# A change to a kernel

A Trainium2 kernel in Tile for eight cores. Each change is traced through the code before it is run; then its result is given, and at the end why.

## The inputs

From the reference program:

~~~python
D_MODEL = 1024
BATCH = 1
SEQ = 512
DEPTH = 2
GRID_W = 64
CTX_LEN = 256
ROPE_BASE = 10000.0
EPS = 1e-6
NEG = -1e30
N_MOD = 9
D_GROUP = D_MODEL // 4
MLA_HEADS = 4
MLA_NOPE = 64
MLA_ROPE = 32
MLA_V = 64
MLA_Q_RANK = 192
MLA_KV_RANK = 128
SC_WIDTH = D_GROUP
SC_K = 3
WA_HEADS = 4
WA_KV_HEADS = 2
WA_HEAD_DIM = 64
WINDOW = 128
BLOCK = 128
CF_WIDTH = D_GROUP
CF_K = 31
D_FF = 2816
IN_SIZES = (MLA_Q_RANK, MLA_KV_RANK, MLA_ROPE, 3 * SC_WIDTH,
            WA_HEADS * WA_HEAD_DIM, 2 * WA_KV_HEADS * WA_HEAD_DIM, 2 * CF_WIDTH)
D_IN = sum(IN_SIZES)
D_MIX = MLA_HEADS * MLA_V + SC_WIDTH + WA_HEADS * WA_HEAD_DIM + CF_WIDTH
kernel_name = "hybrid_parallel_group_dit_block"
_drawn_inputs = setup_float32
def setup_float32(seed: int = 0) -> dict:
    key = jax.random.key(0)
    ks = iter(jax.random.split(key, 40))
    f32 = jnp.float32
    def nrm(shape, scale):
        return jax.random.normal(next(ks), shape, f32) * scale
    def gain(shape):
        return 1.0 + 0.05 * jax.random.normal(next(ks), shape, f32)
    L, D = DEPTH, D_MODEL
    return {
        "x": nrm((BATCH, SEQ, D), 1.0),
        "c": nrm((BATCH, D), 1.0),
        "ctx": nrm((BATCH, CTX_LEN, D), 1.0),
        "c_ctx": nrm((D,), 1.0),
        "w_mod": nrm((L, D, N_MOD * D), D ** -0.5),
        "b_mod": nrm((L, N_MOD * D), 0.02),
        "g_ffn1": gain((L, D)),
        "w1_gate": nrm((L, D, D_FF), D ** -0.5),
        "w1_up": nrm((L, D, D_FF), D ** -0.5),
        "w1_down": nrm((L, D_FF, D), D_FF ** -0.5),
        "g_mix": gain((L, D)),
        "w_in": nrm((L, D, D_IN), D ** -0.5),
        "g_mla_q": gain((L, MLA_Q_RANK)),
        "w_mla_uq": nrm((L, MLA_Q_RANK, MLA_HEADS * (MLA_NOPE + MLA_ROPE)), MLA_Q_RANK ** -0.5),
        "g_mla_kv": gain((L, MLA_KV_RANK)),
        "w_mla_ukv": nrm((L, MLA_KV_RANK, MLA_HEADS * (MLA_NOPE + MLA_V)), MLA_KV_RANK ** -0.5),
        "w_sc_conv": nrm((L, SC_K, SC_WIDTH), SC_K ** -0.5),
        "wa_sink": nrm((L, WA_HEADS), 0.5),
        "w_cf_conv": nrm((L, CF_K, CF_WIDTH), CF_K ** -0.5),
        "b_cf_conv": nrm((L, CF_WIDTH), 0.02),
        "g_cf_ln": gain((L, CF_WIDTH)),
        "b_cf_ln": nrm((L, CF_WIDTH), 0.02),
        "w_out": nrm((L, D_MIX, D), D_MIX ** -0.5),
        "g_ffn2": gain((L, D)),
        "w2_gate": nrm((L, D, D_FF), D ** -0.5),
        "w2_up": nrm((L, D, D_FF), D ** -0.5),
        "w2_down": nrm((L, D_FF, D), D_FF ** -0.5),
        "g_final": gain((D,)),
    }
def setup_float32(seed=0):
    import zlib
    import numpy as np
    out = dict(_drawn_inputs(seed))
    spreads = {}
    factors = {'g_mla_q': 8.0,
     'g_mla_kv': 7.487,
     'wa_sink': 64.0,
     'b_cf_conv': 8.0,
     'g_cf_ln': 4.287,
     'b_cf_ln': 8.0}
    for name, (base, spread) in spreads.items():
        noise = np.random.default_rng([zlib.crc32(name.encode()), seed]).standard_normal(out[name].shape)
        drawn = base * np.exp(spread * noise) if base else spread * noise
        out[name] = __import__('jax').numpy.asarray(drawn.astype(out[name].dtype))
    for name, factor in factors.items():
        out[name] = (out[name] * factor).astype(out[name].dtype)
    return out
def setup_inputs():
    return {k: jnp.asarray(v).astype(jnp.bfloat16) for k, v in setup_float32(0).items()}
~~~

## The kernel

This version passes the check below. Parts that the changes do not touch are left out, as marked.

~~~python
import ml_dtypes
import numpy as np
import concourse.bass as bass
from concourse import mybir
F32 = mybir.dt.float32
BF = mybir.dt.bfloat16
F16 = mybir.dt.float16
I32 = mybir.dt.int32
AF = mybir.ActivationFunctionType
OP = mybir.AluOpType
AX = mybir.AxisListType
SH8 = ("core_a", "core_b", "hbm")
GROUP = [list(range(8))]
P = 128
# ... lines 15 to 24 left out
def _rope(d, npart):
    inv = 10000.0 ** (-np.arange(0, d // 2, 2, dtype=np.float32) / np.float32(d // 2))
    nf = d // 4
    cos = np.zeros((8, npart, 64), np.float32)
    sin = np.zeros((8, npart, 64), np.float32)
    perm = np.zeros((P, P), np.float32)
    for p in range(npart):
# ... lines 32 to 36 left out
        for r in range(8):
            pos = np.full(64, r, np.float32) if e < d // 2 else np.arange(64, dtype=np.float32)
            a = (pos * f).astype(np.float32)
            cos[r, p] = np.cos(a)
            sin[r, p] = np.sin(a) * (-1.0 if first else 1.0)
# ... lines 42 to 45 left out
        self.W = 5 * n
class Half:
    def __init__(self, name, v, h, ex, rc, part):
# ... lines 49 to 64 stand in the diff
        c = Coro(prio, gen)
        c.eng, c.need = eng, need
        self.fired.append((c, 0.0))
    def settle(self, end):
        for what, delay in self.fired:
            if isinstance(what, Coro):
                what.ready = end
                self.live.append(what)
            else:
                self.events[what] = end + delay
        del self.fired[:]
    def run(self):
        self.settle(0.0)
        del self.steps[:]
# ... lines 79 to 91 stand in the diff
            del self.steps[:]
            try:
# ... lines 94 to 114 stand in the diff
    def __getattr__(self, name):
        fn, key, model = getattr(self.eng, name), self.key, self.model
        def call(out, *a, **k):
            src = a[0] if a and hasattr(a[0], "shape") else out
            n = int(np.prod((src if name.startswith("reduce") or name == "tensor_reduce" else out).shape[1:]))
            if key == "S":
                dur = 0.07 + n * 0.00083 + (0.1 if "bias" in k else 0.0)
            elif key == "G":
                dur = 0.1 + n * 0.0024
            else:
                dur = 0.07 + n * 0.00104
            model.cost(key, dur)
            return fn(out, *a, **k)
        return call
def kernel(tc, ins, outs):
    nc = tc.nc
    T = nc.tensor
    model = Model()
    V, S, G = (Timed(e, k, model) for e, k in ((nc.vector, "V"), (nc.scalar, "S"), (nc.gpsimd, "G")))
    fire, spawn = model.fire, model.spawn
# ... lines 135 to 137 left out
    tabs_np = np.stack([cM, sM, cW, sW], axis=2).reshape(8 * P, 4 * 64)
    mask_np = np.zeros((8, 2, P, 512), np.float32)
    kp = np.arange(512)
    for r in range(8):
        for hf in range(2):
            for row in range(P):
                q = r * 64 + hf * 32 + row % 32
                mask_np[r, hf, row] = np.where(np.abs(kp - q) <= 128, 0.0, -1e30)
    tabs_d = nc.inline_tensor(tabs_np, name="rope_tabs")
    mask_d = nc.inline_tensor(mask_np.transpose(0, 2, 1, 3).reshape(8 * P, 1024).astype(bf), name="win_mask")
    cst_np = np.zeros((P, 6, P), np.float32)
    cst_np[:, 0] = np.eye(P)
# ... lines 150 to 154 left out
    L = Stream("L", 64, 0)
    C = Stream("C", 32, 1)
    with tc.sbuf_pool(name="const", bufs=1) as cp, tc.sbuf_pool(name="wts", bufs=1) as wp, \
# ... lines 158 to 160 left out
        def ps(dt=F32):
            model.banks += 1
            return pp.tile([P, 512 if dt == F32 else 1024], dt, tag="ps", name="ps")
        def sb(shape, dt, tag, bufs=2):
            return kp_.tile(shape, dt, tag=tag, name=tag, bufs=bufs)
        latest = [None]
        ORDER = mybir.DependencyInfo(mybir.DependencyClass.NoSync, mybir.DependencyReason.SCHED_ONLY)
        def mm(out, lhsT, rhs, start, stop):
            latest[0] = T.matmul(out, lhsT, rhs, start=start, stop=stop, skip_group_check=True).ins.name
            model.cost("T", max(0.0266, int(np.prod(rhs.shape[1:])) * 0.000513))
        def warm(k):
            for _ in range(k):
                T.matmul(scratch[:, 0:256], identb, cstf[:, 0:256], start=True, stop=True, skip_group_check=True)
        model.warm = warm
        def tr(out, in_, ident):
            T.transpose(out, in_, ident)
            model.cost("T", 0.066)
        def rel(n=1):
            model.banks -= n
        pid_sp = nc.sync.partition_id()
# ... lines 181 to 186 left out
        cst = cp.tile([P, 6, P], BF, name="cst")
        cstf = cst[:].rearrange("p a b -> p (a b)")
        identb = cst[:, 0, :]
        ones = cst[:, 1, :]
        ones64 = cst[:, 2, :]
        xt = {}
        for st, src in ((L, "x"), (C, "ctx")):
            t = sb([P, 2, 8, 64], F16, "vc_L" if st is L else "vt_L", 1)[:].rearrange("p a b c -> p (a b c)").bitcast(BF)
            xt[st.name] = t
        nc.sync.dma_start(out=xt["L"][:64, 0:1024], in_=ins["x"][0, :, :])
        nc.scalar.dma_start(out=cstf[:, 0:2 * P], in_=cst_d[:, 0:2 * P])
        last = []
# ... lines 199 to 204 stand in the diff
        def sdma(out, in_, **kw):
            tc.add_manual_dep(nc.sync.dma_start(out=out, in_=in_, **kw).ins, last[-1].name, ORDER)
        sent = []
        def exchange(stream, out, src, **how):
            with tc.collective(replica_groups=GROUP, shared_outs=[out], sems=1, stream=stream) as cc:
                (rv,) = cc.sems
                inc = cc.remote_dma_broadcast_einops(out, src, remote_sem=rv, **how)
                cc.wait_inc(rv, inc, acquire=[out])
            if sent:
                tc.add_manual_dep(cc.last_trigger.ins, sent[-1].name, ORDER)
# ... lines 215 to 225 stand in the diff
        def load_va(l, e):
            ra = cp.tile([96, P], BF, name=f"ra{l}")
            e(out=ra[0:72, :], in_=ins["b_mod"][l].rearrange("(a p) -> a p", p=P))
            for k, nm in enumerate(("g_ffn1", "g_mix", "g_ffn2")):
                e(out=ra[72 + 8 * k:80 + 8 * k, :], in_=ins[nm][l].rearrange("(a p) -> a p", p=P))
            raw["a", l] = ra
        def load_vb(l, e):
            rb = cp.tile([85, P], BF, name=f"rb{l}")
            G.memset(rb[:], 0.0)
            e(out=rb[0:62, :], in_=ins["w_cf_conv"][l].rearrange("k (t p) -> (k t) p", p=P))
            e(out=rb[62:68, :], in_=ins["w_sc_conv"][l].rearrange("k (t p) -> (k t) p", p=P))
            for k, nm in enumerate(("b_cf_conv", "g_cf_ln", "b_cf_ln")):
                e(out=rb[68 + 2 * k:70 + 2 * k, :], in_=ins[nm][l].rearrange("(t p) -> t p", p=P))
            e(out=rb[74:75, :], in_=ins["g_mla_kv"][l:l + 1, :])
            e(out=rb[75:76, :], in_=ins["g_mla_q"][l:l + 1, 0:128])
            e(out=rb[76:77, 0:64], in_=ins["g_mla_q"][l:l + 1, 128:192])
            if l == 1:
                e(out=rb[77:85, :], in_=ins["g_final"].rearrange("(a p) -> a p", p=P))
            raw["b", l] = rb
        def make_vec(k, l):
            n = 96 if k == "a" else 85
            pt = ps(dt=BF)
            tr(pt[:, 0:n], raw[k, l][:, :], identb[0:n, 0:n])
            v = cp.tile([P, n], F32, name=f"v{k}{l}")
            V.tensor_copy(v[:], pt[:, 0:n])
            rel()
            (vA if k == "a" else vB)[l] = v
        load_va(0, nc.gpsimd.dma_start)
# ... lines 254 to 259 left out
        ident16 = cp.tile([P, P], F16, name="ident16")
        perm16 = cp.tile([P, 2, P], F16, name="perm16")
        tabs = cp.tile([P, 4, 64], F32, name="tabs")
        mask = cp.tile([P, 2, 512], BF, name="mask")
        def sigmoid(out, x):
            m = out.shape[0]
            S.activation(out, x, AF.Relu, bias=k44[0:m])
            S.activation(out, out, AF.Exp, scale=-1.0)
            S.activation(out, out, AF.Ln, scale=float(np.exp(np.float32(44.0))), bias=kone[0:m])
            S.activation(out, out, AF.Exp, scale=-1.0)
        def rsqrt(src, w, scale, tag):
            a = sb([P, w], F32, tag, 1)[:]
            S.activation(a, src, AF.Ln, scale=scale, bias=keps[:])
# ... lines 273 to 281 left out
        def mod_mm(l, a, b):
            k = b - a
            pm = ps()
            for i in range(k):
                mm(pm[:, 4 * i:4 * i + 4], big[:, (a + i) * P:(a + i + 1) * P], cs16[:], True, True)
            v = pm[:, 0:4 * k].rearrange("p (a b) -> p a b", b=4)
            lo = sb([P, 24, 2], F32, "modlo", 1)
            S.copy(lo[:, 0:k, :], v[:, :, 2:4])
            mine = sb([P, 24, 2], F32, "modmine", 2)
# ... lines 291 to 298 stand in the diff
            base = a // 8
            red = sb([P, 24, 2], F32, "modred", 1)
            V.tensor_reduce(red[:].rearrange("p a b -> p (a b)"), every[:].rearrange("p r f -> p f r"), AX.X, OP.add)
            V.tensor_tensor(mods[l][:, a:b, :], red[:], vA[l][:, a:b].unsqueeze(2).to_broadcast([P, k, 2]), OP.add)
            A = cp.tile([P, 8, 2], F32, name=f"A{l}_{base}")
# ... lines 304 to 307 left out
            if base != 3:
                Gx = cp.tile([P, 8, 2], F32, name=f"G{l}_{base}")
# ... lines 310 to 312 left out
            fire("mod", l, base, delay=0.8)
# ... lines 314 to 316 left out
        ffw, mixw = {}, {}
        def load_gu(l, w):
            wg = wp.tile([P, 8, 352], BF, tag="wg", name="wg", bufs=2)
            wu = wp.tile([P, 8, 352], BF, tag="wu", name="wu", bufs=2)
            for t, nm in ((wg, "gate"), (wu, "up")):
                src = ins[f"w{w}_{nm}"][l].rearrange("(c p) f -> p c f", p=P)
# ... lines 323 to 336 stand in the diff
            for b in ((1184, 1248), (1248, 1184)):
                wdma(out=wi[:, :, b[0]:b[0] + 64], in_=src[:, :, b[1]:b[1] + 64])
# ... lines 339 to 345 stand in the diff
            wdma(out=wuq[:, 0, :], in_=ins["w_mla_uq"][l, 0:128, :])
            wdma(out=wuq[0:64, 1, :], in_=ins["w_mla_uq"][l, 128:192, :])
            wukv = wp.tile([P, 512], BF, tag="wukv", name="wukv", bufs=1)
            wdma(out=wukv[:], in_=ins["w_mla_ukv"][l])
            sink = wp.tile([P, 1], BF, tag="sink", name="sink", bufs=1)
# ... lines 351 to 357 stand in the diff
            wdma(out=wo[:, 2:4, :], in_=w[256:512].rearrange("(c p) f -> p c f", p=P))
            wdma(out=wo[:, 6:8, :], in_=w[768:1024].rearrange("(c p) f -> p c f", p=P))
            wdma(out=wo[:, 0:2, :], in_=w[0:256].rearrange("(c p) f -> p c f", p=P))
            for kv in range(2):
# ... lines 362 to 367 stand in the diff
            V.tensor_copy(wkr[:].rearrange("p c (a b) -> p c a b", a=4),
                          wi[:, :, 320:352].unsqueeze(2).to_broadcast([P, 8, 4, 32]))
            mixw[l]["wkr"] = wkr
            fire("wi", l)
        def prep_abs(l):
            m = mixw[l]
            wuq, wukv = m["wuq"], m["wukv"]
            sinkf = wp.tile([P, 1], F32, tag="sinkf", name="sinkf", bufs=1)
            V.tensor_copy(sinkf[:], m["sinkb"][:])
            wvc = wp.tile([P, 4, 64], BF, tag="wvc", name="wvc", bufs=1)
            V.tensor_copy(wvc[:], wukv[:].rearrange("p (h s d) -> p h s d", h=4, s=2)[:, :, 1, :])
            wqT = wp.tile([64, 4, 256], BF, tag="wqT", name="wqT", bufs=1)
            wkT = wp.tile([64, 4, P], BF, tag="wkT", name="wkT", bufs=1)
            pt = ps(dt=BF)
            for h in range(4):
                for k in range(2):
                    tr(pt[0:64, h * 256 + k * P:h * 256 + (k + 1) * P], wuq[:, k, h * 96:h * 96 + 64], identb)
            S.copy(wqT[:], pt[0:64, 0:1024].rearrange("p (h r) -> p h r", h=4))
            pt = ps(dt=BF)
            for h in range(4):
                tr(pt[0:64, h * P:(h + 1) * P], wukv[:, h * P:h * P + 64], identb)
            S.copy(wkT[:], pt[0:64, 0:512].rearrange("p (h r) -> p h r", h=4))
            rel(2)
            yield "T1"
            wab = wp.tile([P, 2, 2, 4, P], F16, tag="wab", name="wab", bufs=1)
            wqr = wp.tile([P, 2, 4, 32], F16, tag="wqr", name="wqr", bufs=1)
            for k in range(2):
                gq = vB[l][:, 75 + k:76 + k]
                pa = ps()
                for h in range(4):
                    mm(pa[:, h * P:(h + 1) * P], wqT[:, h, k * P:(k + 1) * P], wkT[:, h, :], True, True)
                pav = pa[:, :].rearrange("p (h c) -> p h c", h=4)
                S.activation(wab[:, 0, k], pav, AF.Copy, scale=gq)
                V.scalar_tensor_tensor(wab[:, 1, k], pav, gq, wab[:, 0, k], OP.mult, OP.subtract)
                V.tensor_scalar(wqr[:, k], wuq[:, k, :].rearrange("p (h e) -> p h e", h=4)[:, :, 64:96], gq, None, OP.mult)
                rel()
# ... lines 404 to 410 stand in the diff
                g = G.tensor_tensor(dg[:, k:k + 2, :], identb.unsqueeze(1).to_broadcast([P, 2, P]),
                                vB[l][:, k:k + 2].unsqueeze(2).to_broadcast([P, 2, P]), OP.mult)
                tc.add_manual_dep(g.ins, latest[0], ORDER)
                yield "G"
            fire("dg", l)
# ... lines 416 to 419 left out
        L.h = cp.tile([P, 8, 64], F32, name="h_L")
        C.h = cp.tile([P, 8, 32], F32, name="h_C")
        L.gath = rcL[:, 0:8 * L.W].rearrange("p (r f) -> p r f", r=8)
        C.gath = rcC[:, :, 0:C.W]
        for st in (L, C):
            st.edge = cp.tile([P, 10, 64], F16, name="edge_" + st.name)
            G.memset(st.edge[:, 0, :], 0.0)
            G.memset(st.edge[:, 9, :], 0.0)
# ... lines 428 to 434 left out
        for i in range(2):
            part = cp.tile([P, 8, 8, 32], F16, name=f"part_L{i}")
            halves.append(Half(f"L{i}", 0, L.h[:, :, 32 * i:32 * i + 32],
                               exL[:, 2048 * i:2048 * i + 2048].rearrange("p (r f) -> p r f", r=8),
                               rcL[:, 2048 * i:2048 * i + 2048].rearrange("p (r f) -> p r f", r=8), part[:]))
        part = cp.tile([P, 8, 8, 32], F16, name="part_C")
        HC = Half("C", 1, C.h[:], exC[:], rcC[:], part[:])
        def load_h(st):
            pt = ps(dt=BF)
            for c in range(8):
                tr(pt[:, c * st.n:(c + 1) * st.n], xt[st.name][: st.n, c * P:(c + 1) * P], identb[: st.n, : st.n])
# ... lines 446 to 461 left out
        def normed(hs, A, *key):
            t = []
            def pre():
                t.append(times(hs.h, A, hs.name))
                fire("hA", hs.name, *key)
                return
                yield
            spawn(hs.prio, pre(), "V")
            r = yield from norm_r(hs.h, 32, hs.name)
            yield "V", 0.0, (("hA", hs.name) + key,)
            return t[0], r.unsqueeze(1).to_broadcast([P, 8, 32])
        def pre_mix(hs, st, hf, l):
            yield "S", 0.0, (("mod", l, 3),)
            q = slice(32 * hf, 32 * hf + 32)
            A, B, _ = coef(l, 3, hs.v)
            t, r = yield from normed(hs, A, l, 3)
            V.tensor_tensor(t, t, r, OP.mult)
            V.tensor_tensor(st.yh[:, :, q], t, B.to_broadcast([P, 8, 32]), OP.add)
            fire("yh", hs.name, l)
# ... lines 481 to 483 left out
            fire("yl", hs.name, l)
        def resid(h, src, Gv, tag):
            V.tensor_tensor(h, h, src if Gv is None else times(src, Gv, tag), OP.add)
        def ffn(st, l, w):
            base = 0 if w == 1 else 6
            prio = st.prio
            y = sb([P, 8, 32], F16, "y_" + st.name, 1)
            if (l, w) == (0, 1):
                yield "S"
                r = yield from norm_r(st.h, 32, st.name)
                yield "V"
                t = times(st.h, r.unsqueeze(1), st.name)
                yield "V", 0.0, (("mod", l, base),)
                A, B, Gv = coef(l, base, st.v)
                V.tensor_tensor(t, t, A.to_broadcast([P, 8, 32]), OP.mult)
            else:
                yield "S", 0.0, (("mod", l, base),)
                A, B, Gv = coef(l, base, st.v)
# ... lines 502 to 509 stand in the diff
            def post(f, fm, pg, pu):
                t = sb([P, 256], F32, "fa", 4)[0:fm]
                sigmoid(t, pg[0:fm, 0:256])
# ... lines 513 to 516 left out
                V.tensor_tensor(hid[0:fm, f, :], t, pu[0][0:fm, 0:256], OP.mult)
                rel()
                fire("hid", f, *key)
            for f in range(3):
                fm = FT[f]
                pg = ps()
                for c in range(8):
                    mm(pg[0:fm, 0:256].rearrange("p (r t) -> p r t", t=32), wg[:, c, f * P:f * P + fm],
                       st.ex[:, :, c * 32:(c + 1) * 32], c == 0, c == 7)
                pu = []
                spawn(prio, post(f, fm, pg, pu), "S")
                yield "T1"
                pu.append(ps())
                for c in range(8):
                    mm(pu[0][0:fm, 0:256].rearrange("p (r t) -> p r t", t=32), wu[:, c, f * P:f * P + fm],
                       st.ex[:, :, c * 32:(c + 1) * 32], c == 0, c == 7)
                fire("u", f, *key)
                yield "T1", 0.0, ((("d", l, w), ("hid", 0) + key, ("hid", 1) + key, ("hid", 2) + key) if f == 2 else ())
            wd = ffw[l, w][2]
            def evac(j, pd, eng):
                o = st.part[:, :, j, :]
                i_ = pd[:, 256 * (j % 2):256 * (j % 2) + 256].rearrange("p (r t) -> p r t", r=8)
                if eng == "V":
# ... lines 540 to 544 left out
                fire("pt", j, *key)
                return
                yield
            for j in range(0, 8, 2):
                pd = ps()
                for i in range(2):
                    for f in range(3):
                        fm = FT[f]
                        mm(pd[:, 256 * i:256 * i + 256], wd[0:fm, f, (j + i) * P:(j + i + 1) * P], hid[0:fm, f, :], f == 0, f == 2)
                spawn(prio, evac(j, pd, "S"), "S")
# ... lines 555 to 565 stand in the diff
            yield "V"
            resid(st.h, psum[:, 0:256].rearrange("p (c t) -> p c t", c=8), None, st.name)
            rel()
# ... lines 569 to 571 left out
        def mix_in(st, l):
            n, v, prio = st.n, st.v, st.prio
            nm = st.name
            full = not (v == 1 and l == 1)
            lat = v == 0
            hn = ("L0", "L1") if lat else ("C",)
            yield "T1", 0.0, (("wi", l),) + tuple(("yh", k, l) for k in hn)
            m = mixw[l]
            wi, wkr = m["wi"], m["wkr"]
# ... lines 581 to 584 left out
            def cols(a):
                return lambda c: wi[:, c, a:a + P]
            pX = ps()
            pay = sb([P, st.W], F16, "pay_" + nm, 1)
            X = pX[:, 0:8 * n].rearrange("p (a t) -> p a t", t=n)
            pL = []
            def latents():
                X = pL[0][:, 0:3 * n].rearrange("p (a t) -> p a t", t=n)
                sq = sb([P, 3, n], BF, "lsq" + nm, 1)
                S.activation(sq[:, 2], X[:, 2], AF.Square, scale=128 ** -0.5)
                if full:
                    S.activation(sq[:, 0:2], X[:, 0:2], AF.Square, scale=192 ** -0.5)
                yield "T1"
# ... lines 598 to 675 left out
            if full:
                for hl in range(2):
                    proj(X[:, 4 + hl], cols(1120 + hl * P))
            def keys_part():
                if lat:
                    z16 = sb([P, 4, n], F16, "z16", 1)
                    S.copy(z16[:], X[:, 3:7])
                    S.copy(pay[:, 4 * n:5 * n], X[:, 7])
                    rel()
                    yield "T1"
                    pr = ps()
                    R = pr[:, 0:4 * n].rearrange("p (a t) -> p a t", t=n)
                    mm(R[:, 0], perm16[:, 0, :], z16[:, 0], True, True)
                    mm(R[:, 1:4], perm16[:, 1, :], z16[:, 1:4], True, True)
                    yield "V"
                    t1, t2 = (sb([P, 256], F32, "fa", 4)[:].rearrange("p (a t) -> p a t", a=4) for _ in range(2))
                    V.tensor_tensor(t1[:, 0], z16[:, 0], tabs[:, 0, :], OP.mult)
                    V.tensor_tensor(t1[:, 1:4], z16[:, 1:4], tabs[:, 2:3, :].to_broadcast([P, 3, n]), OP.mult)
                    V.tensor_tensor(t2[:, 0], R[:, 0], tabs[:, 1, :], OP.mult)
                    V.tensor_tensor(t2[:, 1:4], R[:, 1:4], tabs[:, 3:4, :].to_broadcast([P, 3, n]), OP.mult)
                    V.tensor_tensor(pay[:, 2 * n:4 * n].rearrange("p (a t) -> p a t", a=2), t1[:, 0:4:3], t2[:, 0:4:3], OP.add)
                    rel()
                else:
                    S.copy(pay[:, 2 * n:4 * n].rearrange("p (a t) -> p a t", a=2), X[:, 3:7:3])
                    S.copy(pay[:, 4 * n:5 * n], X[:, 7])
                fire("pay", 0, nm, l)
# ... lines 702 to 704 left out
                yield "V" if lat else "S"
                for hl in range(2):
                    for kv in range(2):
                        h = kv * 2 + hl
                        pr_ = slice(64 * kv, 64 * kv + 64)
                        if lat:
                            V.tensor_tensor(st.qblk[pr_, :, h, :], blk(t1[pr_, 1 + hl]), blk(t2[pr_, 1 + hl]), OP.add)
                        else:
                            S.copy(st.qblk[pr_, :, h, :], blk(X[pr_, 4 + hl]))
                if not lat:
                    rel()
                fire("qw", nm, l)
# ... lines 717 to 724 stand in the diff
            yield "T1"
            pZ = ps()
            Z = pZ[:, 0:4 * n].rearrange("p (a t) -> p a t", t=n)
            for i in range(4):
                proj(Z[:, i], cols(1632 + i * P))
                if i < 3:
                    yield "T"
            edge = sb([P, 2, 2, 16], F16, "edge" + nm, 1)
            def gate():
# ... lines 734 to 738 left out
                yield "G"
                G.tensor_copy(edge[:, :, 0, 0:15], st.upad[:, :, 15:30])
                G.tensor_copy(edge[:, :, 1, 0:15], st.upad[:, :, n:n + 15])
                fire("edge", nm, l)
            spawn(prio + 0.3, gate(), "S")
            yield "T1"
            pY = ps()
            Y = pY[:, 0:6 * n].rearrange("p (a t) -> p a t", t=n)
            for i in (2, 3, 4, 5, 0, 1):
# ... lines 748 to 753 stand in the diff
            st.bg = sb([P, 2, n], F32, "bg_" + nm, 1)
            S.copy(st.bg[:], Y[:, 0:2])
            yield "V"
            V.tensor_tensor(st.tpad[:, :, 1:n + 1], cg[:], Y[:, 4:6], OP.mult)
            rel()
# ... lines 759 to 766 stand in the diff
            yield "V", 0.0, (("gath", st.name, l),)
            if st is L:
                vc = sb([P, 2, 8, n], F16, "vc_L", 1)[:]
            else:
                vc = sb([P, 256], F32, "fa", 4)[:].bitcast(F16).rearrange("p (s r t) -> p s r t", s=2, r=8)
            V.tensor_copy(vc[:, 0], st.gath[:, :, 0:n])
            V.tensor_copy(vc[:, 1], st.gath[:, :, 4 * n:5 * n])
            vf = vc.rearrange("p s r t -> p (s r t)")
            yield "T1"
            pt = ps(dt=F16)
            for b in range(2 * nb):
                tr(pt[:, b * P:(b + 1) * P], vf[:, b * P:(b + 1) * P], ident16[:])
# ... lines 779 to 783 left out
            fire("vt", st.name, l)
        def convs(st, l):
            n = st.n
            nm = st.name
            yield "G", 0.0, (("halo", nm, l), ("dg", l))
            def e(i):
                return st.edge[:, bass.ds(pid_g + i, 1), :].rearrange("p o (a s k) -> p (o a) s k", a=2, s=2)
            G.tensor_copy(st.upad[:, :, 0:15], e(0)[:, :, 1, 0:15])
            G.tensor_copy(st.upad[:, :, 15 + n:30 + n], e(2)[:, :, 0, 0:15])
            G.tensor_copy(st.tpad[:, :, 0:1], e(0)[:, :, 1, 15:16])
            G.tensor_copy(st.tpad[:, :, n + 1:n + 2], e(2)[:, :, 0, 15:16])
            yield "T1"
# ... lines 796 to 798 left out
            for t in range(2):
                for k in range(31):
                    if k % 8 == 7:
                        yield "T"
# ... lines 803 to 843 left out
        def attn(st, l, hf, kind):
# ... lines 845 to 879 left out
            nmx = sb([P, 1], F32, tag + "nm", 1)
# ... lines 881 to 885 left out
                V.tensor_tensor(nmx[:], nmx[:], m["nsink"][:], OP.min)
# ... lines 887 to 905 left out
            yield "T1"
            pt = ps(dt=F16)
            for b in range(o // P):
                tr(pt[:, b * P:(b + 1) * P], p[:, b * P:(b + 1) * P], ident16[:])
# ... lines 910 to 915 left out
            yield "T1", 0.0, tuple(("vt", s.name, l) for s in srcs)
# ... lines 917 to 920 left out
            if not mla:
# ... lines 922 to 926 left out
                fire("att", nm, l, hf, kind)
# ... lines 928 to 932 left out
            yield "T1"
# ... lines 934 to 940 left out
                pr_ = slice(64 * hh, 64 * hh + 64)
                S.copy(mix[pr_, 0:2, q], pvv[pr_, :, hh, :])
            rel()
# ... lines 944 to 950 stand in the diff
            O = po[:, 0:256].rearrange("p (j t) -> p j t", t=32)
            order = (2, 3, 6, 7, 4, 5, 0, 1)
            for j in range(8):
                for i, c in enumerate(order):
                    mm(O[:, j], mixw[l]["wo"][:, c, j * P:(j + 1) * P], st.mix[:, c, q], i == 0, i == 7)
# ... lines 956 to 958 left out
            fire("mo", half.name, l)
        def final(half, hf):
            yield "S"
            t, r = yield from normed(half, vB[1][:, 77:85].unsqueeze(2), 2, 0)
            yo = sb([P, 8, 32], BF, "y_" + half.name, 1)
            V.tensor_tensor(yo[:], t, r, OP.mult)
            yield "T2"
            row = slice(32 * hf, 32 * hf + 32)
            for k, cp_ in enumerate((V.tensor_copy, S.copy)):
                pt = ps(dt=BF)
                for c in range(4):
                    tr(pt[0:32, c * P:(c + 1) * P], yo[:, 4 * k + c, :], identb)
                cp_(ot[row, 512 * k:512 * k + 512], pt[0:32, 0:512])
            rel(2)
            yield "P", 0.0, (("a2a", "L1", 1, 2),)
            gather(half.name, og[row], ot[row])
            dst = outs[0][0].rearrange("(r h t) d -> h t r d", h=2, t=32)[hf]
# ... lines 976 to 979 left out
        def half_stream(i):
# ... lines 981 to 983 left out
            for l in range(2):
                yield from ffn(hs, l, 1)
                yield from pre_mix(hs, L, i, l)
                yield from mix_out(L, hs, i, l)
                yield from ffn(hs, l, 2)
            if og is None:
                og_ = wp.tile([P, 8, 1024], BF, tag="wo", name="og", bufs=1)
                og = og_[0:64]
                ot = wp.tile([P, 3, 1024], BF, tag="wd", name="wd", bufs=2)[:, 0, :]
            yield from final(hs, i)
        def ctx_stream():
# ... lines 995 to 1007 stand in the diff
        def lat_mix():
            for l in range(2):
                yield "P", 0.0, (("yh", "L0", l),)
                L.mix = sb([P, 8, 64], F16, "mix_L", 1)
                yield from mix_in(L, l)
        def chain(*gens):
            for g in gens:
                yield from g
        def nsink(l):
            t = wp.tile([P, 1], F32, tag="nsink", name="nsink", bufs=1)
            V.tensor_scalar(t[:], mixw[l]["sink"][:], -1.0, None, OP.mult)
# ... lines 1019 to 1092 stand in the diff
            (3, chain(values(L, 0), values(L, 1))),
            (4, chain(attn(L, 0, 0, "a"), attn(L, 1, 0, "a"))),
            (5, chain(attn(L, 0, 0, "w"), attn(L, 1, 0, "w"))),
            (6, chain(convs(L, 0), convs(L, 1))),
            (7, chain(attn(L, 0, 1, "a"), attn(L, 1, 1, "a"))),
            (8, chain(attn(L, 0, 1, "w"), attn(L, 1, 1, "w"))),
            (9, chain(values(C, 0), values(C, 1))),
            (HC, ctx_stream()),
# ... lines 1101 to 1107 stand in the diff
        with tc.manual_schedule(engines={E.PE, E.Activation, E.DVE}):
            model.run()
~~~

## The check

Each version is built for the chip and then run in the instruction-level simulator with its race detector on. The run must end, and the outputs must be finite and agree with the reference within bounds. A version can fail by a data race, a semaphore race, a deadlock, NaN or inf, wrong values, a read of memory that it has not written, or a refusal by the build. The simulator fills memory that was never written with NaN and refuses most reads of bytes that still belong to an earlier tile. Tile gives a tile its slot at its first write; tiles of one tag take their slots in the order in which the code first writes them, while other ready work may be reordered; a deadlock over slots is found when the kernel is built.

## Change 1, to the kernel above

~~~diff
--- before.py
+++ after.py
@@ -49,16 +49,29 @@
         self.name, self.v, self.h, self.ex, self.rc, self.part = name, v, h, ex, rc, part
 class Coro:
     def __init__(self, prio, gen):
-        self.prio, self.gen, self.ready, self.waits, self.eng, self.need = prio, gen, 0.0, (), "P", 0
+        self.prio, self.gen, self.ready, self.waits, self.eng, self.need, self.hid = prio, gen, 0.0, (), "P", 0, False
 class Model:
     def __init__(self):
-        self.clock = dict.fromkeys("TSVGP", 0.0)
+        self.clock = dict.fromkeys("TSVGPXD", 0.0)
+        self.now, self.hids = 0.0, 0
         self.live, self.events, self.fired, self.steps, self.banks = [], {}, [], [], 0
     def cost(self, eng, dur):
         if self.steps and self.steps[-1][0] == eng:
             self.steps[-1][1] += dur
         else:
             self.steps.append([eng, dur])
+    def at(self):
+        return self.now + sum(d for _, d in self.steps)
+    def load(self, us):
+        self.clock["D"] = max(self.clock["D"], self.at() + 1.5) + us
+    def loaded(self, *name):
+        self.events[name] = self.clock["D"] + 0.5
+    def comm(self, els):
+        t, x = self.at(), self.clock
+        x["X"] = max(x["X"], t + 0.75) + (0.5 if x["D"] > t else 0.0) + 0.0057 * els
+        return x["X"] + 0.35 - t
+    def hop(self, eng):
+        return 0.2 if eng == "T" else 0.14
     def fire(self, *name, delay=0.0):
         self.fired.append((name, delay))
     def spawn(self, prio, gen, eng="P", need=0):
@@ -79,13 +92,13 @@
         while self.live:
             cand = []
             for c in self.live:
-                if all(w in self.events for w in c.waits) and self.banks + c.need <= 7:
+                if all(w in self.events for w in c.waits) and self.banks + c.need <= 7 and not (c.hid and self.hids > 1):
                     ready = max([c.ready, self.clock[c.eng]] + [self.events[w] for w in c.waits])
                     cand.append((ready, c))
             assert cand, [(c.waits, c.eng, c.need) for c in self.live] + [self.banks]
             first = min(r for r, _ in cand) + 0.03
             start, c = min(((r, c) for r, c in cand if r <= first), key=lambda rc: (rc[1].prio.prio if isinstance(rc[1].prio, Half) else rc[1].prio, rc[0]))
-            lat, done = 0.0, False
+            lat, done, self.now = 0.0, False, start
             idle = start - self.clock["T"]
             if c.eng == "T" and idle > 0.9:
                 self.warm(int(0.5 * idle / 0.15))
@@ -94,21 +107,22 @@
                 y = next(c.gen)
                 y = y if isinstance(y, tuple) else (y,)
                 c.eng, lat, c.waits = y + (0.0, ())[len(y) - 1:]
-                c.need = 0
+                c.need, c.hid = 0, c.eng[-1] == "h"
+                c.eng = c.eng.rstrip("h")
                 if c.eng[-1].isdigit():
                     c.need, c.eng = int(c.eng[-1]), c.eng[0]
             except StopIteration:
                 done = True
             t, prev = start, None
             for eng, dur in self.steps:
-                t = max(t + (0.12 if prev else 0.0), self.clock[eng]) + dur
+                t = max(t + (self.hop(prev) if prev else 0.0), self.clock[eng]) + dur
                 self.clock[eng], prev = t, eng
             del self.steps[:]
-            self.settle(t + 0.12)
+            self.settle(t + (self.hop(prev) if prev else 0.0))
             if done:
                 self.live.remove(c)
             else:
-                c.ready = t + lat + (0.0 if prev == c.eng else 0.12)
+                c.ready = t + lat + (0.0 if prev in (c.eng, None) else self.hop(prev))
 class Timed:
     def __init__(self, eng, key, model):
         self.eng, self.key, self.model = eng, key, model
@@ -199,6 +213,7 @@
         SYNC = mybir.DependencyInfo(mybir.DependencyClass.Sync, mybir.DependencyReason.DATA)
         def wdma(out, in_, **kw):
             d = nc.sync.dma_start(out=out, in_=in_, **kw)
+            model.load(0.1 + int(np.prod(out.shape)) * 2 / 350e3)
             if len(last) > 3:
                 tc.add_manual_dep(d.ins, last[-2].name, SYNC)
             last.append(d.ins)
@@ -215,11 +230,13 @@
             if len(sent) > 1:
                 tc.add_manual_dep(cc.barrier_signals[0], sent[-2].name, ORDER)
             sent.append(cc.last_trigger.ins)
+            return model.comm(int(np.prod(out.shape[1:])) // 8 * (2 if out.dtype == F32 else 1))
         def gather(stream, out, src):
-            exchange(stream, out, src, repeat="R p f -> S p R f")
+            return exchange(stream, out, src, repeat="R p f -> S p R f")
         def load_wmod(l, a, b):
             for k in range(a, b, 12):
                 wdma(out=big[:, k * P:(k + 12) * P], in_=ins["w_mod"][l, :, k * P:(k + 12) * P])
+                model.loaded("wmod", l, k)
         load_wmod(0, 0, 24)
         nc.scalar.dma_start(out=xt["C"][:32, 0:1024], in_=ins["ctx"][0, :, :])
         vA, vB, raw = [None, None], [None, None], {}
@@ -291,8 +308,7 @@
             V.tensor_tensor(mine[:, 0:k, :], v[:, :, 0:2], lo[:, 0:k, :], OP.add)
             rel()
             every = sb([P, 8, 48], F32, "modall", 1)
-            gather("M", every[:], mine[:].rearrange("p a b -> p (a b)"))
-            return every
+            return every, gather("M", every[:], mine[:].rearrange("p a b -> p (a b)"))
         AB = {}
         def mod_red(l, a, b, every):
             k = b - a
@@ -323,14 +339,14 @@
                 for a in (0, 4):
                     wdma(out=t[:, a:a + 4, :], in_=src[:, a:a + 4, :])
             ffw[l, w] = [wg, wu, None]
-            fire("gu", l, w, delay=5.0)
+            model.loaded("gu", l, w)
         def load_d(l, w):
             wd = wp.tile([P, 3, 1024], BF, tag="wd", name="wd", bufs=2)
             for a in (0, 1):
                 wdma(out=wd[:, a, :], in_=ins[f"w{w}_down"][l, a * P:(a + 1) * P])
             wdma(out=wd[0:96, 2, :], in_=ins[f"w{w}_down"][l, 256:352])
             ffw[l, w][2] = wd
-            fire("d", l, w, delay=2.5)
+            model.loaded("d", l, w)
         def load_wi(l):
             wi = wp.tile([P, 8, 2144], BF, tag="wi", name="wi", bufs=1)
             src = ins["w_in"][l].rearrange("(c p) f -> p c f", p=P)
@@ -339,7 +355,8 @@
             for a in range(0, 8, 2):
                 for b in (slice(0, 1184), slice(1312, 2144)):
                     wdma(out=wi[:, a:a + 2, b], in_=src[:, a:a + 2, b])
-            mixw[l] = dict(wi=wi)
+            mixw.setdefault(l, {})["wi"] = wi
+            model.loaded("wil", l)
         def load_ab(l):
             wuq = wp.tile([P, 2, 384], BF, tag="wuq", name="wuq", bufs=1)
             G.memset(wuq[64:128, 1, :], 0.0)
@@ -351,7 +368,8 @@
             for h in range(4):
                 sdma(out=sink[32 * h:32 * h + 32, :], in_=ins["wa_sink"][l:l + 1, h:h + 1].to_broadcast([32, 1]),
                      allow_slow_non_contiguous=True)
-            mixw[l].update(wuq=wuq, wukv=wukv, sinkb=sink)
+            mixw.setdefault(l, {}).update(wuq=wuq, wukv=wukv, sinkb=sink)
+            model.loaded("ab", l)
         def load_wo(l):
             wo = wp.tile([P, 8, 1024], BF, tag="wo", name="wo", bufs=1)
             w = ins["w_out"][l]
@@ -362,6 +380,7 @@
                 wdma(out=wo[64 * kv:64 * kv + 64, 4:6, :],
                                   in_=w[512 + 128 * kv:640 + 128 * kv].rearrange("(c p) f -> p c f", p=64))
             mixw[l]["wo"] = wo
+            model.loaded("wo", l)
         def prep_wkr(l):
             wi = mixw[l]["wi"]
             wkr = wp.tile([P, 8, P], BF, tag="wkr", name="wkr", bufs=1)
@@ -404,7 +423,6 @@
                 yield "T1"
             m.update(wab=wab, wqr=wqr, sink=sinkf, wvc=wvc)
             fire("abs", l)
-        AG = 2.6
         dg = big[:, 0:68 * P].rearrange("p (k j) -> p k j", j=P)
         def prep_dg(l):
             for k in range(0, 68, 2):
@@ -502,8 +520,9 @@
                 t, r = yield from normed(st, A, l, base)
                 V.tensor_tensor(t, t, r, OP.mult)
             V.tensor_tensor(y[:], t, B.to_broadcast([P, 8, 32]), OP.add)
-            gather(st.name, st.ex, y[:].rearrange("p c t -> p (c t)"))
-            yield "T1", AG, (("gu", l, w),)
+            lat = gather(st.name, st.ex, y[:].rearrange("p c t -> p (c t)"))
+            yield "T1h", lat, (("gu", l, w),)
+            model.hids += 1
             wg, wu, _ = ffw[l, w]
             hid = sb([P, 3, 256], F16, "hid", 2)
             key = (st.name, l, w)
@@ -555,11 +574,12 @@
                 spawn(prio, evac(j + 1, pd, "V"), "V")
                 if j < 6:
                     yield "T1"
+            model.hids -= 1
             fire("ffn", st.name, l, w)
             yield "P", 0.0, tuple(("pt", j) + key for j in range(8))
-            exchange(st.name, st.rc, st.part.rearrange("p r c t -> p r (c t)"), rearrange="R P S F -> S P R F")
+            lat = exchange(st.name, st.rc, st.part.rearrange("p r c t -> p r (c t)"), rearrange="R P S F -> S P R F")
             fire("a2a", *key)
-            yield "T1", 2.8
+            yield "T1", lat
             psum = ps()
             for q in range(8):
                 mm(psum[:, 0:256], ident16[:], st.rc[:, q, :], q == 0, q == 7)
@@ -717,8 +737,7 @@
             spawn(prio - 0.3, keys_part(), "S")
             def send():
                 yield "P", 0.0, (("pay", 0, nm, l), ("pay", 1, nm, l))
-                gather(nm, st.gath, pay[:])
-                fire("gath", nm, l, delay=AG)
+                fire("gath", nm, l, delay=gather(nm, st.gath, pay[:]))
             spawn(prio - 0.3, send())
             if not full:
                 return
@@ -748,6 +767,7 @@
                 proj(Y[:, i], cols(352 + i * P))
                 if i != 1:
                     yield "T"
+            fire("yproj", nm, l)
             yield "S"
             cg = sb([P, 2, n], F32, "cg" + nm, 1)
             S.copy(cg[:], Y[:, 2:4])
@@ -759,8 +779,7 @@
             yield "G"
             G.tensor_copy(edge[:, :, :, 15], st.tpad[:, :, 1:n + 1:n - 1])
             yield "P", 0.0, (("edge", nm, l),)
-            gather(nm + "e", st.edge[:, 1:9, :], edge[:].rearrange("p a b c -> p (a b c)"))
-            fire("halo", nm, l, delay=2.2)
+            fire("halo", nm, l, delay=gather(nm + "e", st.edge[:, 1:9, :], edge[:].rearrange("p a b c -> p (a b c)")))
         def values(st, l):
             n = st.n
             nb = st.N // P
@@ -944,7 +963,7 @@
             fire("att", nm, l, hf, kind)
         def mix_out(st, half, hf, l):
             nm = st.name
-            yield "T1", 0.0, (("conv", nm, l), ("att", nm, l, hf, "a"), ("att", nm, l, hf, "w"))
+            yield "T1", 0.0, (("wo", l), ("conv", nm, l), ("att", nm, l, hf, "a"), ("att", nm, l, hf, "w"))
             _, _, Gv = coef(l, 3, st.v)
             q = slice(32 * hf, 32 * hf + 32)
             po = ps()
@@ -995,13 +1014,14 @@
             yield "P", 0.0, (("h0",),)
             HC.prio = C.prio = -0.5
             yield from ffn(HC, 0, 1)
+            HC.prio = C.prio = 2.5
             C.mix = sb([P, 8, 32], F16, "mix_C", 1)
             yield from pre_mix(HC, C, 0, 0)
             yield from mix_in(C, 0)
-            HC.prio = 10
+            HC.prio = -0.5
             yield from mix_out(C, HC, 0, 0)
             yield from ffn(HC, 0, 2)
-            HC.prio = -0.5
+            HC.prio = C.prio = -0.5
             yield from ffn(HC, 1, 1)
             yield from pre_mix(HC, C, 0, 1)
             yield from mix_in(C, 1)
@@ -1019,74 +1039,76 @@
             mixw[l]["nsink"] = t
         def mods3(l, which):
             for a in which:
-                ev = mod_mm(l, a, a + 24)
-                yield "V", AG
+                yield "T1", 0.0, (("wmod", l, a), ("wmod", l, a + 12), ("va", l))
+                ev, lat = mod_mm(l, a, a + 24)
+                yield "V", lat
                 mod_red(l, a, a + 24, ev)
-                yield "T1"
-        def prep():
-            yield "T3"
+        def start():
+            yield "T3", 3.5
             load_h(L)
             load_h(C)
-            ev = mod_mm(0, 0, 24)
+            ev, _ = mod_mm(0, 0, 24)
             make_vec("a", 0)
+            fire("va", 0)
             fire("h0")
             yield "V", 0.9
             mod_red(0, 0, 24, ev)
-            yield "V"
+            yield "V", 3.0
+            V.tensor_copy(ident16[:], identb)
+            yield from mods3(0, (24, 48))
+        def loads():
+            load_gu(0, 1)
             load_d(0, 1)
             wdma(out=cstf[:, 2 * P:], in_=cst_d[:, 2 * P:])
+            load_ab(0)
             load_wmod(0, 24, 72)
             load_vb(0, sdma)
+            model.loaded("vb", 0)
             load_wi(0)
             sdma(out=tabs[:].rearrange("p a b -> p (a b)"), in_=tabs_d[bass.ds(pid_sp * P, P), :])
-            load_ab(0)
+            load_wo(0)
+            sdma(out=mask[:].rearrange("p a b -> p (a b)"), in_=mask_d[bass.ds(pid_sp * P, P), :])
+            load_gu(0, 2)
+            load_d(0, 2)
+            load_va(1, sdma)
+            load_vb(1, sdma)
+            model.loaded("vb", 1)
             for st in (L, C):
                 G.memset(st.qblk[:], 0.0)
                 G.memset(st.qrblk[:], 0.0)
-            yield "V", 3.0
-            V.tensor_copy(ident16[:], identb)
-            yield "T1", 5.0
-            yield from mods3(0, (24, 48))
-            make_vec("b", 0)
-            V.tensor_copy(perm16[:], cst[:, 3:5, :])
-            load_wo(0)
-            sdma(out=mask[:].rearrange("p a b -> p (a b)"), in_=mask_d[bass.ds(pid_sp * P, P), :])
-            spawn(20, prep_dg(0), "G")
-            yield "V", 10.0
-            prep_wkr(0)
-            yield "T2"
-            yield from prep_abs(0)
-            nsink(0)
-            load_gu(0, 2)
-            load_va(1, sdma)
-            load_vb(1, sdma)
-            load_d(0, 2)
             yield "P", 0.0, tuple(("ffn", s, 0, 1) for s in ("L0", "L1", "C"))
             load_gu(1, 1)
             load_d(1, 1)
-            yield "P", 0.0, (("q", "L", 0), ("q", "C", 0))
+            yield "P", 0.0, (("dgdone", "L", 0), ("dgdone", "C", 0))
+            load_wmod(1, 0, 72)
+            yield "P", 0.0, (("yproj", "L", 0), ("yproj", "C", 0), ("q", "L", 0), ("q", "C", 0))
             load_wi(1)
             load_ab(1)
-            yield "T2", 0.0, (("dgdone", "L", 0), ("dgdone", "C", 0))
-            load_wmod(1, 0, 72)
-            make_vec("a", 1)
-            make_vec("b", 1)
-            yield "T1", 22.0
-            yield from mods3(1, (0, 24, 48))
-            spawn(20, prep_dg(1), "G")
-            yield "V"
-            prep_wkr(1)
-            yield "T2", 0.0, (("mo", "L0", 0), ("mo", "L1", 0), ("mo", "C", 0))
+            yield "P", 0.0, (("mo", "L0", 0), ("mo", "L1", 0), ("mo", "C", 0))
             load_wo(1)
-            yield from prep_abs(1)
-            nsink(1)
             yield "P", 0.0, tuple(("ffn", s, 0, 2) for s in ("L0", "L1", "C"))
             load_gu(1, 2)
             load_d(1, 2)
+        def prep(l):
+            if l:
+                yield "T1", 0.0, (("vb", 1), ("dgdone", "L", 0), ("dgdone", "C", 0))
+                make_vec("a", 1)
+                fire("va", 1)
+            yield "T1", 0.0, (("vb", l), ("mod", l, 6))
+            make_vec("b", l)
+            spawn(20, prep_dg(l), "G")
+            if l == 0:
+                yield "V"
+                V.tensor_copy(perm16[:], cst[:, 3:5, :])
+            yield "V", 0.0, (("wil", l),) + ((("yproj", "L", 0), ("yproj", "C", 0)) if l else ())
+            prep_wkr(l)
+            yield "T2", 0.0, (("ab", l),) + ((("mo", "L0", 0), ("mo", "L1", 0), ("mo", "C", 0)) if l else ())
+            yield from prep_abs(l)
+            nsink(l)
         for k, x in enumerate((halves[0], halves[1], L, HC, C)):
             x.prio = (0, 1, 2, 10, 10)[k]
-        load_gu(0, 1)
         for p_, g in (
+            (-2, loads()),
             (0, half_stream(0)),
             (1, half_stream(1)),
             (2, lat_mix()),
@@ -1101,7 +1123,10 @@
             (11, attn(C, 0, 0, "a")),
             (12, attn(C, 0, 0, "w")),
             (13, convs(C, 0)),
-            (-1, prep()),
+            (-1, start()),
+            (1.5, prep(0)),
+            (1.5, prep(1)),
+            (1.4, mods3(1, (0, 24, 48))),
         ):
             spawn(p_, g)
         E = mybir.EngineType
~~~

### Trace

1. The hunks in order.
- `Coro` gains `hid`. `Model` gains clocks X and D, `now`, `hids`, `at`, `load`, `loaded`, `comm` and `hop`.
- `run` refuses a `hid` coroutine while `self.hids > 1`, strips an "h" suffix, and prices hops differently.
- `wdma` calls `model.load`. `exchange` and `gather` return a latency. `load_wmod`, `load_gu`, `load_d`, `load_wi`, `load_ab` and `load_wo` call `model.loaded`.
- `mod_mm` returns a pair. `AG` goes. The yield in `ffn` becomes `"T1h"` with the counter `hids` (tag `hid`, 2 slots).
- `mix_in` fires `yproj`. `mix_out` also waits for `("wo", l)`. The context priorities move.
- `prep` is split into `start`, `loads`, `prep(0)`, `prep(1)` and a separate `mods3(1, ...)`. Among the tags touched by order: wg, wu, wd, wi, wo, wuq, wukv, sink, wkr, and the buffer `big`.

2. Can the new scheduler code crash? `"T1h"[-1] == "h"` sets `hid`. `rstrip("h")` gives "T1", and the digit test gives need 1 and engine "T". For "V" or "P" the strip changes nothing. `clock` has T, S, V, G, P, X and D, so every key exists. `load_wmod(0, 0, 24)` runs before `run`, with `now` 0.0 set in `__init__`. `comm` for `st.ex` takes 8·256 // 8 = 256 elements. Printed uses of `AG` (`ffn`, `send`, `mods3`) are all replaced. Both printed callers of `mod_mm` unpack two values.

3. Event names. `load_wmod(0, 24, 72)` steps by 12 and yields k = 24, 36, 48 and 60. `mods3(0, (24, 48))` waits for a and a+12: (24, 36), then (48, 60). For layer 1 the names are 0, 12, 24, 36, 48 and 60, and the waits use exactly those pairs. `("va", 0)` is fired in `start`, and `("va", 1)` in `prep(1)`. `("ab", l)`, `("wil", l)` and `("wo", l)` are each recorded by a loader, and `("vb", l)` in `loads`.

4. First trip. All coroutines start on "P" at 0.0, and the lowest priority, -2, is `loads()`. Up to its first yield it emits gu(0,1), d(0,1), the rest of `cst`, ab(0), wmod 24–71, vb(0), wi(0), tabs, wo(0), mask, gu(0,2), d(0,2), va(1), vb(1) and the memsets of `qblk` and `qrblk`. Tags wg, wu and wd take two tiles in two slots. wi, wo, wuq and wukv take their first tile each. No slot must be freed, and every later read follows its write in code order.

5. Is `mixw[0]` present when `load_ab(0)` now precedes `load_wi(0)`? Both use `setdefault(l, {})`, and `load_wo(0)` comes after both. `load_wi` no longer replaces the dict, so `wuq`, `wukv` and `sinkb` survive.

6. `ident16` and `perm16`. `ident16` is copied in `start`, 3.0 µs after `mod_red(0, 0, 24)`. The printed early reader is the `psum` loop at the end of `ffn`. That follows a gather of about 3 µs and 72 matmuls of 256 columns, each 0.131 µs, hence over 9 µs of modelled work, so the copy is emitted first. `perm16` is copied in `prep(0)` before `prep_wkr(0)` fires `("wi", 0)`, which `mix_in` awaits.

7. Buffer `big`. Columns 24·128 to 72·128 hold wmod(0), and dg(0) overwrites columns 0 to 68·128. Could dg be emitted before the modulation matmuls have read? `prep(0)` waits for `("mod", 0, 6)`, fired by the last `mod_red`, after all matmuls of layer 0. `load_wmod(1, 0, 72)` waits for `dgdone` of L and C. `mods3(1)` needs those loads. `prep(1)` spawns `prep_dg(1)` only after `("mod", 1, 6)`. The chain wmod 0, dg 0, wmod 1, dg 1 is complete in code order, and dependency tracking adds the waits.

8. Layer-1 mixing weights. `load_wi(1)` reuses the single wi slot. Wi's printed projections end at the Y loop, and `yproj` fires after it, for L and C both. The q events are kept. `load_ab(1)` takes wuq, wukv and sink, last read by `prep_abs(0)`. The omitted lines that fire q cannot be checked for their wait on `abs`. The wait on q before `load_ab(1)` is retained from the earlier code. `prep_wkr(1)` waits for `wil` and both `yproj`, so the wkr(0) projections are already emitted.

9. `prep_abs(1)` rewrites sinkf, wab, wqr and wvc, and `nsink(1)` rewrites nsink. The wait is `mo` of L0, L1 and C, which follows every layer-0 `att`. `nsink(l)` runs in the same step as `fire("abs", l)`.

10. Do the waits inside `loads` form a circle? The order is ffn(0,1) of three streams, dgdone, yproj with q, mo, ffn(0,2). ffn(0,1) needs gu and d (0,1). dgdone needs dg(0) and halo. mo(0) needs wo(0). ffn(0,2) needs gu and d (0,2). All those loads belong to the first trip, so nothing awaits a load queued behind its own wait. `mods3(1)` needs va(1), fired before `prep(1)` waits for mod(1,6): no circle. The third wg tile, gu(1,1), is emitted after every reader of gu(0,1); the fourth, gu(1,2), after ffn(0,2).

11. Tag hid. Three streams share two slots. `model.hids += 1` comes in the step that allocates, and `-= 1` after the last down matmul is emitted. With two holders a third is not a candidate. The holders wait only for banks, their posts and `("d", l, w)`, so they finish. The fixed PE order then has every reader of the oldest hid tile before the third tile's work. This gate removes a slot cycle; it adds none.

12. Tag fa has 4 slots, used by posts (one each), `keys_part` (two) and the context `values` (one). Could a new interleaving place a fifth writer on the fixed Activation order ahead of something the oldest reader needs? The bank cap of 7 and the two-hid gate reduce the overlap: posts hold pg, and pu once it is allocated. No printed line excludes five, but a late release by itself is only a wait. A cycle also needs the releasing instruction to sit behind the blocked one, and no such cycle follows from the printed lines.

13. PSUM banks. `start` asks for 3, `make_vec` and `mod_mm` run in steps asking for 1, and `prep_abs` opens with "T2" for its two `ps` calls. After `rel(2)` each trip takes one. The yields cover the banks held at once.

14. Collectives. `exchange` only gains a return value. The lines with `wait_inc`, `sent[-1]` and `sent[-2]` are unchanged, and every core builds the same order.

15. Weighing. No fault was established. The riskiest access is the load of wmod(1) into `big`, closed by the two `dgdone` waits and by `("mod", 1, 6)` before dg(1). The remaining doubt is a slot cycle over fa or another small tag under the new static order, only possible and never shown. The forecast is a pass.

Verdict before the run: it passes the check (chance of passing: 73 in 100).

### Result

The version passed the check.

## Why change 1 passed

A near version deadlocked:

~~~text
concourse.bass_interp.DeadlockException: Deadlock detected!
Tile wg_2896 (needed by I-2898, InstDMACopy from kernel.py::214) is waiting for a slot of tag 'wg' (without tag= or offset=, a tile's tag is its name) of pool 'wts' (bufs=2); all of that tag's slots are held by wg_237, wg_929.
Tile hid_2555 (needed by I-2592, InstTensorTensor from kernel.py::140) is waiting for a slot of tag 'hid' (without tag= or offset=, a tile's tag is its name) of pool 'work' (bufs=2); all of that tag's slots are held by hid_2330, hid_2521.
If the tiles on a line above must be live at the same time, raise bufs= for their tag or give some of them another tag.
[cut]
~~~

From that version to this one:

~~~diff
--- before.py
+++ after.py
@@ -50,9 +50,9 @@
 class Coro:
     def __init__(self, prio, gen):
-        self.prio, self.gen, self.ready, self.waits, self.eng, self.need = prio, gen, 0.0, (), "P", 0
+        self.prio, self.gen, self.ready, self.waits, self.eng, self.need, self.hid = prio, gen, 0.0, (), "P", 0, False
 class Model:
     def __init__(self):
         self.clock = dict.fromkeys("TSVGPXD", 0.0)
-        self.now = 0.0
+        self.now, self.hids = 0.0, 0
         self.live, self.events, self.fired, self.steps, self.banks = [], {}, [], [], 0
     def cost(self, eng, dur):
@@ -93,5 +93,5 @@
             cand = []
             for c in self.live:
-                if all(w in self.events for w in c.waits) and self.banks + c.need <= 7:
+                if all(w in self.events for w in c.waits) and self.banks + c.need <= 7 and not (c.hid and self.hids > 1):
                     ready = max([c.ready, self.clock[c.eng]] + [self.events[w] for w in c.waits])
                     cand.append((ready, c))
@@ -108,5 +108,6 @@
                 y = y if isinstance(y, tuple) else (y,)
                 c.eng, lat, c.waits = y + (0.0, ())[len(y) - 1:]
-                c.need = 0
+                c.need, c.hid = 0, c.eng[-1] == "h"
+                c.eng = c.eng.rstrip("h")
                 if c.eng[-1].isdigit():
                     c.need, c.eng = int(c.eng[-1]), c.eng[0]
@@ -521,5 +522,6 @@
             V.tensor_tensor(y[:], t, B.to_broadcast([P, 8, 32]), OP.add)
             lat = gather(st.name, st.ex, y[:].rearrange("p c t -> p (c t)"))
-            yield "T1", lat, (("gu", l, w),)
+            yield "T1h", lat, (("gu", l, w),)
+            model.hids += 1
             wg, wu, _ = ffw[l, w]
             hid = sb([P, 3, 256], F16, "hid", 2)
@@ -573,4 +575,5 @@
                 if j < 6:
                     yield "T1"
+            model.hids -= 1
             fire("ffn", st.name, l, w)
             yield "P", 0.0, tuple(("pt", j) + key for j in range(8))
~~~

The easiest place to break is the tag in `hid = sb([P, 3, 256], F16, "hid", 2)`: two slots, but three `ffn` streams (L0, L1, C) each take a tile. PE, Activation and DVE follow the model's order, so a third tile's first write can be placed on Vector ahead of work that a holder still needs.

The near version's message shows this: `hid_2555`, needed by a TensorTensor, waits while `hid_2330` and `hid_2521` hold both slots. The matching printed write is `V.tensor_tensor(hid[0:fm, f, :], ...)`. The instruction behind it that a holder needs is not named; likely a later Vector `hid` write or evacuation. The line for `wg_2896` is likely downstream: readers of an older gate tile cannot finish.

Here `not (c.hid and self.hids > 1)` refuses a third `"T1h"` step. `model.hids += 1` runs in the step that takes the tile; `model.hids -= 1` runs only once the last down matmul is emitted, after the f == 2 wait on all three `hid` events. So at least one holder's `hid` writes and reads are all placed before the third tile's first write, and its slot can be freed. The deciding rule, slots given at first write in a fixed engine order, comes from the code, the stated Tile behaviour and the message.

On a chip. No chip run of this version is shown, and a pass in the simulator leaves that open.

The trace in hindsight. Step 11 decided it: it found the two-slot tag, the three streams and the counter that is raised with the allocation and lowered after the last down matmul. It argues from the PE order; the blocked instruction in the near run is a TensorTensor, and the f == 2 wait on the `hid` events covers the holders' Vector writes too.

Step 11 says more than the gate gives where it names the oldest tile. The counter does not record which holder finishes, so the newer holder may be the one whose readers all come first; one finished holder is enough to free a slot.

Step 8 rests partly on left-out lines: what `q` waits for, and the wkr projections. Step 10 also does, since the firing of `dgdone` is not printed. The result settles step 12's open doubt about `fa` for this build: no slot cycle was found.

To carry over. When a model fixes engine order and more streams than slots share a tag, check that a gate counts holders from the step that allocates until the last reader is emitted, with the holder's writes placed before that reader.
